# A change to a kernel

A Trainium2 kernel in raw Bass. Each change is traced through the code before it is run; then its result is given, and at the end why.

## The inputs

From the reference program:

~~~python
D_MODEL = 1024
BATCH = 1
SEQ = 512
DEPTH = 1
CHUNK = 64
EPS = 1e-6
ROPE_THETA = 10000.0
NEG_INF = -1e30
ATT_HEADS = 8
ATT_KV_HEADS = 2
ATT_HEAD_DIM = D_MODEL // ATT_HEADS
WINDOW = 128
WINDOW_CHUNKS = WINDOW // CHUNK
RET_HEADS = D_MODEL // 256
RET_QK_DIM = 256
RET_V_DIM = 512
PEER_HEADS = 8
N_KEYS = 128
N_EXPERTS = N_KEYS * N_KEYS
PEER_QUERY_DIM = 256
PEER_TOPK = 16
PEER_TOKEN_BLOCK = 128
PLE_DIM = 256
ATT_Q_W = ATT_HEADS * ATT_HEAD_DIM
ATT_KV_W = ATT_KV_HEADS * ATT_HEAD_DIM
RET_QK_W = RET_HEADS * RET_QK_DIM
RET_V_W = RET_HEADS * RET_V_DIM
IN_SPLITS = (ATT_Q_W, ATT_KV_W, ATT_KV_W, RET_QK_W, RET_QK_W, RET_V_W, RET_V_W, D_MODEL, D_MODEL)
IN_W = sum(IN_SPLITS)
kernel_name = "hybrid_swa_retention_peer_block"
_drawn_inputs = setup_inputs
def setup_inputs(seed: int = 0) -> dict:
    key = jax.random.key(seed)
    ks = jax.random.split(key, 20)
    f32 = jnp.float32
    nrm = lambda k, shape, scale: jax.random.normal(k, shape, f32) * scale
    gain = lambda k, shape: 1.0 + 0.02 * jax.random.normal(k, shape, f32)
    return {
        "x": nrm(ks[0], (BATCH, SEQ, D_MODEL), 1.0),
        "p": nrm(ks[1], (DEPTH, BATCH, SEQ, PLE_DIM), 1.0),
        "mix_norm": gain(ks[2], (DEPTH, D_MODEL)),
        "w_in": nrm(ks[3], (DEPTH, D_MODEL, IN_W), D_MODEL ** -0.5),
        "attn_sinks": nrm(ks[4], (DEPTH, ATT_HEADS), 1.0),
        "w_o_att": nrm(ks[5], (DEPTH, ATT_Q_W, D_MODEL), ATT_Q_W ** -0.5),
        "w_o_ret": nrm(ks[6], (DEPTH, RET_V_W, D_MODEL), RET_V_W ** -0.5),
        "w_out": nrm(ks[7], (DEPTH, D_MODEL, D_MODEL), D_MODEL ** -0.5),
        "ffn_norm": gain(ks[8], (DEPTH, D_MODEL)),
        "w_peer_query": nrm(ks[9], (DEPTH, D_MODEL, PEER_HEADS * PEER_QUERY_DIM), D_MODEL ** -0.5),
        "peer_sub_keys": nrm(ks[10], (DEPTH, 2, N_KEYS, PEER_QUERY_DIM // 2), (PEER_QUERY_DIM // 2) ** -0.5),
        "peer_down": nrm(ks[11], (DEPTH, N_EXPERTS, D_MODEL), D_MODEL ** -0.5),
        "peer_up": nrm(ks[12], (DEPTH, N_EXPERTS, D_MODEL), PEER_HEADS ** -0.5),
        "ple_norm": gain(ks[13], (DEPTH, D_MODEL)),
        "w_ple_gate": nrm(ks[14], (DEPTH, D_MODEL, D_MODEL), D_MODEL ** -0.5),
        "w_ple_proj": nrm(ks[15], (DEPTH, PLE_DIM, D_MODEL), PLE_DIM ** -0.5),
        "final_norm": gain(ks[16], (D_MODEL,)),
    }
def setup_inputs(seed=0):
    import zlib
    import numpy as np
    out = dict(_drawn_inputs(seed))
    spreads = {}
    factors = {'attn_sinks': 8.0, 'ple_norm': 38.508, 'final_norm': 8.173}
    for name, (base, spread) in spreads.items():
        noise = np.random.default_rng([zlib.crc32(name.encode()), seed]).standard_normal(out[name].shape)
        drawn = base * np.exp(spread * noise) if base else spread * noise
        out[name] = __import__('jax').numpy.asarray(drawn.astype(out[name].dtype))
    for name, factor in factors.items():
        out[name] = (out[name] * factor).astype(out[name].dtype)
    return out
~~~

## The kernel

This version passes the check below. Parts that the changes do not touch are left out, as marked.

~~~python
from contextlib import ExitStack
import numpy as np
import concourse.bass as bass
from concourse import mybir
F32 = mybir.dt.float32
F32R = mybir.dt.float32r
U32 = mybir.dt.uint32
ALU = mybir.AluOpType
ACT = mybir.ActivationFunctionType
AX_X = mybir.AxisListType.X
D, S, CHUNK, EPS = 1024, 512, 64, 1e-6
AH, AKV, ADH = 8, 2, 128
RH, RDK, RDV = 4, 256, 512
PH, NKEY, TOPK = 8, 128, 16
PLE = 256
NEG = -1e30
P = 128
KT = D // P
TT = S // P
# ... lines 20 to 26 left out
UW = 1024
RAW = 4
RING = 8
# ... lines 30 to 52 left out
UNITS = weight_units()
NU = len(UNITS)
UNIT = {k: n for n, k in enumerate(UNITS)}
DN0, UP0 = UNIT[("dn", 0)], UNIT[("up", 0)]
LEAD = 5
# ... lines 58 to 91 left out
for _k, _n in OUT.items():
# ... lines 93 to 97 left out
        _units = [LAST_UNIT[_k]]
    for _u in _units:
        USED_AT[_u] = _n
# ... lines 101 to 116 stand in the diff
        def sem(name):
            return ctx.enter_context(nc.semaphore(name))
        xT = sb("xT", [P, KT, S])
        raw = sb("raw", [P, RAW, UW])
        w_hi = sb("w_hi", [P, RING, UW], F32R)
        w_lo = sb("w_lo", [P, RING, UW], F32R)
        h_hi = sb("h_hi", [P, KT, S], F32R)
        h_lo = sb("h_lo", [P, KT, S], F32R)
        b_hi = sb("b_hi", [P, KT, S], F32R)
        b_lo = sb("b_lo", [P, KT, S], F32R)
        small = sb("small", [P, SMALL])
        ident, ones = small[:, 0:128], small[:, 128:256]
        iota = small[:, 256:384]
# ... lines 130 to 134 left out
        def cut(at, n):
            assert at + n <= SCRATCH, (at, n)
            return scr[:, at:at + n]
        def cut3(at, a, b):
            return cut(at, a * b).rearrange("p (a b) -> p a b", a=a)
        yacc = cut3(0, KT, S)
        tile2 = cut3(4096, 2, S)
        prod = cut(5120, S)
# ... lines 143 to 163 left out
        rope_a = cut3(13824, 2, S)
        mask = cut(12800, 1024).rearrange("p (t k) -> p t k", t=TT)
        k_swap, q_swap = cut3(9728, 2, S), cut3(11776, 2, S)
        smax, negmax, psum4, esink, rden = (misc[:, 48 + 4 * n:52 + 4 * n] for n in range(5))
        s12 = cut(5632, 4096).rearrange("p (m t k) -> p m t k", m=8, t=TT)
        taken = cut(11776, 1024).rearrange("p (t k) -> p t k", t=TT)
# ... lines 170 to 198 stand in the diff
        hi_done = sem("hi_done")
        lo_done = sem("lo_done")
        proj_done = sem("proj_done")
# ... lines 202 to 209 left out
        sq_ready, sq_used, ss_done = sem("sq_ready"), sem("sq_used"), sem("ss_done")
# ... lines 211 to 213 left out
        h_hi_ready, h_ready = sem("h_hi_ready"), sem("h_ready")
# ... lines 215 to 227 left out
        ks_done, s12_ready, s12_free = sem("ks_done"), sem("s12_ready"), sem("s12_free")
        top_ready, gexp_ready = sem("top_ready"), sem("gexp_ready")
        sel_ready, selT_done = sem("sel_ready"), sem("selT_done")
# ... lines 231 to 236 stand in the diff
        acts_landed = [sem("acts_landed0"), sem("acts_landed1")]
        wgt_ready, wgt_hi_ready, wgt_split = sem("wgt_ready"), sem("wgt_hi_ready"), sem("wgt_split")
        up_done, up_added = sem("up_done"), sem("up_added")
        p_hi_ready, p_split, pproj_ready = sem("p_hi_ready"), sem("p_split"), sem("pproj_ready")
# ... lines 241 to 244 left out
        w_rounds = w_d[0:NU // RAW * RAW].rearrange("(r s) p n -> s r p n", s=RAW)
        gate_quads = gate_d.rearrange("g p (i b n) -> b i p g n", b=2, n=JQ * TG)
        act_quads = act_d.rearrange("(i b a) p n -> b i p a n", b=2, a=2)
        gate_pairs = gate_d.rearrange("(i b) p n -> b i p n", b=2)
# ... lines 249 to 256 stand in the diff
            eng.wait_ge(proj_done, OUT[key] + 1)
        def wait_used(eng, u):
            kind, e = UNITS[u]
            if kind == "dn":
                eng.wait_ge(z_done, e + 1)
            elif kind == "up":
                eng.wait_ge(up_done, e + 1)
# ... lines 264 to 268 left out
        def _(sp):
            sp.dma_start(raw[:, 0, :], w_d[0]).then_inc(landed[0], 16)
            sp.dma_start(small[:, :], small_d).then_inc(small_landed, 16)
            for i in range(KT // 2):
                sp.dma_start(xT[:, 2 * i:2 * i + 2, :], xT_d[:, 2 * i:2 * i + 2, :]).then_inc(x_landed[i], 16)
            for s in range(1, RAW):
                sp.dma_start(raw[:, s, :], w_d[s]).then_inc(landed[s], 16)
# ... lines 276 to 279 left out
            for u in range(NU // RAW * RAW, NU):
                sp.wait_ge(lo_done, u - RAW + 1)
                sp.dma_start(raw[:, u % RAW, :], w_d[u]).then_inc(landed[u % RAW], 16)
            for k in range(KT):
                sp.wait_ge(final_ready, k + 1)
                sp.dma_start(out_d[:, k, :], final[:, k, :]).then_inc(stored, 16)
            sp.wait_ge(stored, 16 * KT)
        @block.gpsimd
        def _(pool):
# ... lines 289 to 301 stand in the diff
            tiles = [4]
            def upper(u, u_mod):
                s = u_mod % RAW
                sc.wait_ge(landed[s], 4 * (u - s) + 16)
                if isinstance(u, int) and u >= RING:
                    wait_used(sc, u - RING)
                nc.scalar.activation(w_hi[:, u_mod, :], raw[:, s, :], ACT.Copy).then_inc(hi_done, 1)
# ... lines 309 to 316 left out
            def to_tile(key, func):
                src = output(key)
# ... lines 319 to 326 left out
            def swap_halves(r, dst):
                z = tile2[:, (tiles[0] - 1) % 2, :]
                for half in range(2):
                    at = slice(64 * half, 64 * half + 64)
                    other = slice(64 - 64 * half, 128 - 64 * half)
                    sc.dma_start(dst[at, r % 2, :], z[other]).then_inc(swapped[r % 2], 16)
            def square(r, k):
# ... lines 334 to 337 left out
                dst = sq[:, k % 2, :] if k else ssum
                nc.scalar.activation(dst, xT[:, k, :], ACT.Square).then_inc(sq_ready, 1)
# ... lines 340 to 345 left out
            def norm_upper(r, k):
                sc.wait_ge(normed_ready, KT * r + k + 1)
                nc.scalar.activation(h_hi[:, k, :], normed[:, k % 2, :], ACT.Copy).then_inc(h_hi_ready, 1)
# ... lines 349 to 356 left out
            sc.dma_start(rope_r[:, :, :], rope_r_d).then_inc(rope_r_landed, 16)
            for i in range(2):
                sc.dma_start(decay[:, i, :], decay_d[i]).then_inc(decay_landed[i], 16)
# ... lines 360 to 363 left out
            def transposed_upper(i, cs):
                for c in cs:
                    sc.wait_ge(tr_done, 4 * i + c + 1)
                    nc.scalar.activation(b_hi[:, c, :], bank[:, 6 + c % 2, :], ACT.Copy).then_inc(b_hi_ready, 1)
            for i in range(RH):
                if i > 0:
# ... lines 370 to 373 left out
                    if i + 1 < RH:
                        sc.wait_ge(rs_ready, 4 * i)
                        sc.dma_start(decay[:, (i + 1) % 2, :], decay_d[i + 1]).then_inc(decay_landed[(i + 1) % 2], 16)
                for t in range(TT):
                    src = output(("rv", i, t))
                    if i > 0 and t == 0:
                        sc.wait_ge(y_done, TT * i)
                    nc.scalar.activation(r_v_hi[:, t, :], src, ACT.Copy).then_inc(rv_hi_ready, 1)
                    if i > 0 and t == 0:
                        transposed_upper(i - 1, (2, 3))
                for t in range(TT):
                    src = output(("rg", i, t))
                    nc.scalar.activation(r_g[:, t, :], src, ACT.Silu).then_inc(rg_ready, 1)
# ... lines 387 to 390 left out
            sc.dma_start(rope_a[:, :, :], rope_a_d).then_inc(rope_a_landed, 16)
# ... lines 392 to 394 left out
            for t in range(TT):
                src = output(("av", t))
                nc.scalar.activation(a_v[:, t, :], src[:, 0:AKV * ADH], ACT.Copy).then_inc(av_ready, 1)
# ... lines 398 to 402 left out
            sc.dma_start(mask, mask_d).then_inc(mask_landed, 16)
            for m in range(1, KT - 2):
                to_tile(("gr", m), ACT.Sigmoid)
            for i in range(AH + 4):
# ... lines 407 to 418 left out
                if 0 <= i - 3 < AH:
# ... lines 420 to 423 left out
                    nc.scalar.activation(a_pT.rearrange("p t b q -> p (t b q)"),
                                         bank[:, 5:7, :].rearrange("p a b -> p (a b)"), ACT.Copy).then_inc(pT_ready, 1)
                if 0 <= i - 4 < AH:
# ... lines 427 to 430 left out
                    nc.scalar.activation(b_hi[:, h, :], bank[:, 7, :], ACT.Copy).then_inc(b_hi_ready, 1)
            for m in range(1, KT):
                to_tile(("ga", m), ACT.Sigmoid)
            for m in range(KT):
                sc.wait_ge(yacc_ready, RH * KT + m + 1)
                nc.scalar.activation(h_hi[:, m, :], yacc[:, m, :], ACT.Copy).then_inc(h_hi_ready, 1)
                run_ahead(UNIT[("ga", KT - 1)] + 4 + m)
            for m in range(KT):
                run_ahead(UNIT[("out", m)] + 4)
# ... lines 440 to 445 stand in the diff
                    sc.wait_ge(s12_free, m - 7)
                nc.scalar.activation(s12[:, m % 8].rearrange("p t k -> p (t k)"), bank[:, 2 + m % 2, :],
                                     ACT.Copy).then_inc(s12_ready, 1)
# ... lines 449 to 458 left out
            sc.wait_ge(qp_ready, RAW_Q)
            for m in range(RAW_Q, 2 * PH):
                src = output(("pq", m))
                sc.wait_ge(ks_done, m - 1)
                nc.scalar.activation(tile2[:, m % 2, :], src, ACT.Copy).then_inc(qp_ready, 1)
# ... lines 464 to 468 left out
            def gelu(i, c):
                e = STEP * i + c
                u = DN0 + LEAD + e
                if isinstance(i, int) and i == 0:
                    upper(u, u % RING)
                else:
                    sc.wait_ge(z_done, e - (RING - LEAD - 1))
                    upper(u, (DN0 + LEAD + c) % RING)
# ... lines 477 to 483 stand in the diff
                        act_written[c // 2 % 2], 16)
            def stage_gates(j, q):
                b, t = q // (TG // 4), 4 * (q % (TG // 4))
                if t == 0 and not isinstance(j, int):
                    sc.wait_ge(gate_written[b], 16 * j)
                sc.wait_ge(oh_used, 16 * j + (q + 1))
                nc.scalar.activation(stage[:, b, :, t:t + 4].rearrange("p j t -> p t j"), scattered(q),
                                     ACT.Copy).then_inc(stage_ready, 1)
            def store_gates(j, b):
                sc.wait_ge(stage_ready, 16 * j + 8 * (b + 1))
                sc.dma_start(gate_pairs[b][j], stage[:, b].rearrange("p j t -> p (j t)")).then_inc(gate_written[b], 16)
            def gelu_turn(i):
                for c in range(STEP):
                    gelu(i, c)
            def read_back(i, b):
                sc.dma_start(gates[:, b].rearrange("p g j t -> p g (j t)"), gate_quads[b][i]).then_inc(gate_landed[b], 16)
                for par in range(2):
                    sc.wait_ge(act_written[par], 32 * i + 16 * (b + 1))
                sc.dma_start(acts[:, b].rearrange("p (a j) t -> p a (j t)", a=2), act_quads[b][i]).then_inc(acts_landed[b], 16)
            def gate_turn(j):
                for c in range(STEP):
                    stage_gates(j, 2 * c)
                    gelu(j + (FIRST_Z + 1), c)
                    stage_gates(j, 2 * c + 1)
                    if c == 1 and not isinstance(j, int):
                        store_gates(j - 1, 1)
# ... lines 510 to 535 stand in the diff
                    e = STEP * i + c
                    if isinstance(i, int):
                        upper(UP0 + LEAD + e, (UP0 + LEAD + e) % RING)
                    else:
                        sc.wait_ge(up_done, e - (RING - LEAD - 1))
                        upper(UP0 + LEAD + e, (UP0 + LEAD + c) % RING)
                    if not last or c + AHEAD < STEP:
                        weight_upper(e + AHEAD, (c + AHEAD) % STEP)
                    if not last and c % JQ == JQ - 1:
                        sc.wait_ge(wgt_ready, e + 1)
                        read_back(i + 1, c // JQ)
            for c in range(STEP):
                if c == STEP - 1:
                    for e in range(AHEAD):
                        weight_upper(e, e)
                gelu(NKEY // STEP - 1, c)
                if c == 2:
                    for b in range(2):
# ... lines 554 to 569 stand in the diff
                sc.wait_ge(up_added, k + 1)
                gained_upper(2, k, h_hi)
# ... lines 572 to 587 left out
        def _(pe):
            def mm3(out, a_hi, a_lo, c_hi, c_lo, first, last):
                nc.tensor.matmul(out, a_hi, c_hi, start=first, stop=False)
                nc.tensor.matmul(out, a_hi, c_lo, start=False, stop=False)
                return nc.tensor.matmul(out, a_lo, c_hi, start=False, stop=last)
# ... lines 593 to 646 left out
            def retention_out(i):
                pe.wait_ge(b_ready, 4 * (i + 1))
                for m in range(KT):
                    columns(("wor", i, m), b_hi, b_lo, kt=4, u=UNIT[("wor", 4 * i + m // 2)],
                            at=P * (m % 2), width=2 * P)
# ... lines 652 to 747 left out
            def key_scores(m):
                pe.wait_ge(qp_ready, m + 1)
                if m >= 2:
                    pe.wait_ge(s12_ready, m - 1)
# ... lines 752 to 755 left out
            for m in range(2 * PH):
                if m < RAW_Q:
                    columns(("pq", m), b_hi, b_lo, tiles=(u_ready, KT) if m == 0 else None,
# ... lines 759 to 764 stand in the diff
                    key_scores(m - 1)
            key_scores(2 * PH - 1)
            def down(i, c, halfway=None):
                e = STEP * i + c
                pe.wait_ge(lo_done, e + (DN0 + 1))
                if isinstance(i, int) and i == 0 and c < 2:
                    pe.wait_ge(proj_free[c], (OUT[("pp", 0)] + 1 - c) // 2)
                else:
                    pe.wait_ge(act_ready, e - 1)
                s = (DN0 + c) % RING
# ... lines 775 to 790 stand in the diff
                                               start=n == 1, stop=n == 2)
                ins.then_inc(oh_used, 1)
            def scatter_turn(j):
                for c in range(STEP):
                    down(j + (FIRST_Z + 1), c, halfway=lambda: scatter(j, 2 * c))
                    scatter(j, 2 * c + 1)
            down_turn(0)
            with pe.Fori(1, FIRST_Z) as i:
# ... lines 799 to 814 stand in the diff
                pe.wait_ge(wgt_split, e + 1)
# ... lines 816 to 826 stand in the diff
                    up(i, c)
            up_turn(0)
# ... lines 829 to 835 stand in the diff
                        width=4 * P)
            for m in range(KT):
                embed(m)
            for m in range(KT):
                columns(("pg", m), h_hi, h_lo, tiles=(u_ready, 2 * KT) if m == 0 else None,
# ... lines 841 to 846 left out
        def _(ve):
            steps = [0]
            tiles = [0]
            def step(ins):
                steps[0] += 1
                ins.then_inc(dve_step, 1)
                ve.wait_ge(dve_step, steps[0])
            counts = {}
            def mark(ins, signal):
                counts[signal.name] = counts.get(signal.name, 0) + 1
                ins.then_inc(signal, 1)
                ve.wait_ge(signal, counts[signal.name])
            tt, ts, stt = nc.vector.tensor_tensor, nc.vector.tensor_scalar, nc.vector.scalar_tensor_tensor
            def gained_lower(r, k, lo, hi):
                ve.wait_ge(u_hi_ready, KT * r + k + 1)
                stt(out=lo[:, k, :], in0=xT[:, k, :], scalar=gains[:, r, k:k + 1], in1=hi[:, k, :].bitcast(F32),
                    op0=ALU.mult, op1=ALU.subtract).then_inc(u_ready, 1)
            def add_square(r, k):
                if k > 0:
                    ve.wait_ge(sq_ready, KT * r + k + 1)
                    if k > 1:
                        ve.wait_ge(sq_used, (KT - 1) * r + k - 1)
                    tt(ssum, ssum, sq[:, k % 2, :], ALU.add).then_inc(sq_used, 1)
# ... lines 870 to 945 left out
            for i in range(RH):
# ... lines 947 to 959 left out
                for j in range(TT):
                    ve.wait_ge(rs_done, TT * i + j + 1)
                    n = S - P * j
                    at = slice(S_AT[j], S_AT[j] + n)
# ... lines 964 to 1040 left out
            def scaled_query(m):
                key = ("pq", m)
                wait_output(ve, key)
                if m >= 2:
# ... lines 1045 to 1102 stand in the diff
                return x[:, :, j, q // quads, c:c + 4].unsqueeze(3).to_broadcast([P, 2, 4, P])
# ... lines 1104 to 1155 stand in the diff
                add_square(2, m)
            norm_scale(2)
            for m in range(KT):
                key = ("pg", m)
                wait_output(ve, key)
                mark(tt(tile2[:, tiles[0] % 2, :], proj_bank(key), rrms, ALU.mult), scaled_ready)
# ... lines 1162 to 1168 stand in the diff
            for k in range(KT):
                stt(out=final[:, k, :], in0=xT[:, k, :], scalar=gains[:, 3, k:k + 1], in1=rrms,
                    op0=ALU.mult, op1=ALU.mult).then_inc(final_ready, 1)
def constants():
    f = np.float32
# ... lines 1174 to 1195 left out
def kernel(**inputs):
# ... lines 1197 to 1217 left out
    for n, (kind, i) in enumerate(UNITS):
# ... lines 1219 to 1223 left out
    sinks = np.broadcast_to(a["attn_sinks"][0], (P, AH))
    sub_keys = a["peer_sub_keys"][0].transpose(2, 0, 1).reshape(P, 2 * NKEY)
    small = np.ascontiguousarray(np.concatenate([fixed, gains, sinks, sub_keys], 1))
    nc = bacc.Bacc("TRN2", target_bir_lowering=False, num_devices=1, dynamic_dma_scratch_size=1024)
# ... lines 1228 to 1233 stand in the diff
    block_program(nc, *args)
    r = run_bass_kernel_spmd(nc, [arrays], core_ids=[0])
    return r.results[0]["outT"].transpose(2, 1, 0).reshape(1, S, D)
~~~

## The check

Each version is built for the chip and then run in the instruction-level simulator with its race detector on. The run must end, and the outputs must be finite and agree with the reference within bounds. A version can fail by a data race, a semaphore race, a deadlock, NaN or inf, wrong values, a read of memory that it has not written, or a refusal by the build. The simulator fills memory that was never written with NaN and refuses most reads of bytes that still belong to an earlier tile.

## Change 1, to the kernel above

~~~diff
--- before.py
+++ after.py
@@ -101,16 +101,43 @@
 S_AT = [sum(S - P * i for i in range(j)) for j in range(TT)]
 SMALL = 3 * P + 4 * KT + AH + 2 * NKEY
 SCRATCH = 15104
+TD = S - P
+TDT = TD // P
 TG = 32
-NTG = S // TG
+NTG = TD // TG
 JQ = 4
 STEP = 8
-FIRST_Z = 6
+FIRST_Z = 8
 AHEAD = 2
 RAW_Q = 4
-def block_program(nc, xT_d, w_d, small_d, rope_r_d, decay_d, rope_a_d, mask_d, pT_d, out_d):
+NPAIR = PH * TOPK
+U_SLOTS = 4
+V_SLOTS = 6
+DOTS_HEAD = TOPK
+PLAIN_HEADS = 4
+DOTS_EARLY = (PH - PLAIN_HEADS + 1) * DOTS_HEAD
+DOTS_TURN = 6
+DOTS_LATE = DOTS_EARLY + DOTS_TURN * (NTG // 2)
+DOT_QUADS = (1, 4, 6, 9, 11, 14)
+AXPY_LAG = 8
+def fetch_down_at(n):
+    if n < DOTS_EARLY:
+        return DN0 + 6 + 3 * n // 4
+    if n < DOTS_LATE:
+        j, r = divmod(n - DOTS_EARLY, DOTS_TURN)
+        return DN0 + STEP * (FIRST_Z + 1 + j) - 6 + 4 * r // 3
+    return DN0 + NKEY - 14 + n - DOTS_LATE
+def up_unit_of(n):
+    return 15 * n // 16
+FETCH_DOWN, FETCH_UP, ADD_UP_AT = {}, {}, {}
+for _n in range(NPAIR):
+    FETCH_DOWN.setdefault(fetch_down_at(_n), []).append(_n)
+    FETCH_UP.setdefault(UP0 + LEAD + up_unit_of(_n), []).append(_n)
+    ADD_UP_AT.setdefault(up_unit_of(_n) + AXPY_LAG, []).append(_n)
+def block_program(nc, xT_d, w_d, small_d, rope_r_d, decay_d, rope_a_d, mask_d, pT_d, down_d, up_d, out_d):
     gate_d = nc.dram_tensor("gate_scratch", (NTG, P, NKEY * TG), F32, kind="Internal").ap()
-    act_d = nc.dram_tensor("act_scratch", (NKEY // 2, P, 2 * S), F32, kind="Internal").ap()
+    act_d = nc.dram_tensor("act_scratch", (NKEY // 2, P, 2 * TD), F32, kind="Internal").ap()
+    x_d = nc.dram_tensor("x_scratch", (P, KT, S), F32, kind="Internal").ap()
     with ExitStack() as ctx:
         def sb(name, shape, dt=F32):
             return ctx.enter_context(nc.sbuf_tensor(name, shape, dt))
@@ -170,29 +197,35 @@
         cand = cut(0, 1024).rearrange("p (t k) -> p t k", t=TT)
         val = cut(9728, 1024).rearrange("p (t m k) -> p t m k", t=TT, m=2 * PH)
         idx = cut(10752, 1024).bitcast(U32).rearrange("p (t m k) -> p t m k", t=TT, m=2 * PH)
-        idxf = cut(5632, 1024).rearrange("p (t m k) -> p t m k", t=TT, m=2 * PH)
         top = cut(2048, 512).rearrange("p (t h k) -> p t h k", t=TT, h=PH)
         pos = cut(2560, 512).bitcast(U32).rearrange("p (t h k) -> p t h k", t=TT, h=PH)
-        posu = cut(3072, 512).bitcast(U32).rearrange("p (t h k) -> p t h k", t=TT, h=PH)
-        posf = cut(3584, 512).rearrange("p (t h k) -> p t h k", t=TT, h=PH)
-        pick = cut(0, 2048).rearrange("p (h k j) -> p h k j", h=PH, k=TOPK)
-        row_s = cut(6656, 512).rearrange("p (t n) -> p t n", t=TT)
-        col_s = cut(7168, 512).rearrange("p (t n) -> p t n", t=TT)
-        gate_s = cut(7680, 512).rearrange("p (t n) -> p t n", t=TT)
+        posu = cut(3072, 128).bitcast(U32).rearrange("p (t a k) -> p t a k", t=TT, a=2)
+        posf = cut(3200, 128).rearrange("p (t a k) -> p t a k", t=TT, a=2)
+        idxf = cut(3328, 128).rearrange("p (t a k) -> p t a k", t=TT, a=2)
+        sel_s = cut(1024, 1024).rearrange("p (a t n) -> p a t n", a=2, t=TT)
+        gate_s = cut(3584, 512).rearrange("p (t n) -> p t n", t=TT)
+        expert_of = cut(14592, NPAIR).bitcast(U32)
+        dots, gate_sparse, act_sparse = cut(14720, NPAIR), cut(14848, NPAIR), cut(14976, NPAIR)
+        u_ring = xT.rearrange("p k t -> p (k t)").rearrange("p (r n) -> p r n", r=U_SLOTS)
+        v_ring = cut3(6912, V_SLOTS, D)
+        def v_slot(n):
+            return v_ring[:, n % V_SLOTS, :]
         gsum = misc[:, 72:104]
         stage = cut(0, 8192).rearrange("p (b j t) -> p b j t", b=2, t=TG)
-        gate_hi = b_lo[:, 7, :]
-        gate_lo = cut3(8192, TT, P)
+        gate_hi = b_lo[:, 7, 0:TD]
+        gate_lo = cut3(8192, TDT, P)
+        keysT = cut3(8704, 2, TD)
         onehots = [b[:, 0:6, :].rearrange("p a n -> p (a n)").rearrange("p (b n q k) -> p b n q k", b=2, q=4, n=3)
                    for b in (b_hi, b_lo)]
         def onehot(q, x, n):
             return onehots[q // 2 % 2][:, q % 2, n, x, :]
-        act = cut3(13056, 4, S)
-        gates = cut(0, 4096).rearrange("p (b g j t) -> p b g j t", b=2, g=NTG, j=JQ)
-        acts = cut(4096, 4096).rearrange("p (b j t) -> p b j t", b=2, j=JQ)
-        wgt = cut3(8192, 2, S)
+        act = cut3(13056, 4, TD)
+        gates = cut(0, 8 * TD).rearrange("p (b g j t) -> p b g j t", b=2, g=NTG, j=JQ)
+        acts = cut(8 * TD, 8 * TD).rearrange("p (b j t) -> p b j t", b=2, j=JQ)
+        wgt = cut3(16 * TD, 2, TD)
         pT = cut3(10240, 2, S)
-        pproj = cut3(0, KT, S)
+        y_tok = cut3(0, TT, D)
+        pproj = [cut(at, S) for at in (*range(5632, 8704, S), *range(9728, 10752, S))]
         final = cut3(0, KT, S)
         bank = ctx.enter_context(nc.psum_tensor("bank", [P, 8, 512], F32))
         landed = [sem(f"landed{i}") for i in range(RAW)]
@@ -231,6 +264,13 @@
         oh_compared, oh_ready, oh_used = sem("oh_compared"), sem("oh_ready"), sem("oh_used")
         stage_ready = sem("stage_ready")
         gate_written = [sem("gate_written0"), sem("gate_written1")]
+        x_spilled, x_back = sem("x_spilled"), sem("x_back")
+        htok_done, expert_ready, dot_done = sem("htok_done"), sem("expert_ready"), sem("dot_done")
+        u_landed = [sem(f"u_landed{i}") for i in range(U_SLOTS)]
+        v_landed = [sem(f"v_landed{i}") for i in range(V_SLOTS)]
+        keysT_ready, dots_gelu, act_sparse_ready = sem("keysT_ready"), sem("dots_gelu"), sem("act_sparse_ready")
+        axpy_done, up_tile_done = sem("axpy_done"), sem("up_tile_done")
+        y_act_ready, y_dve_ready, yT_done = sem("y_act_ready"), sem("y_dve_ready"), sem("yT_done")
         z_done, act_ready = sem("z_done"), sem("act_ready")
         act_written = [sem("act_written0"), sem("act_written1")]
         gate_landed = [sem("gate_landed0"), sem("gate_landed1")]
@@ -249,8 +289,14 @@
         act_pairs = act_d.rearrange("(i a) p n -> a i p n", a=STEP // 2)
         def scattered(q):
             return bank[:, 2 + q % 2, :].rearrange("p (t j) -> p t j", t=4)
-        keys_T = bank[:, 4:6, :].rearrange("p n (i b c) -> p n i b c", i=NTG // 2, b=2)
-        gates_T = bank[:, 6:8, :].rearrange("p n (i b c) -> p n i b c", i=NTG // 2, b=2)
+        keys_T = keysT.rearrange("p n (i b c) -> p n i b c", i=NTG // 2, b=2)
+        gates_T = bank[:, 6:8, 0:TD].rearrange("p n (i b c) -> p n i b c", i=NTG // 2, b=2)
+        iota_p = bank[:, 6, TD:S]
+        pick = bank[:, 7, :].rearrange("p (a k j) -> p a k j", a=2, k=TOPK)
+        h_tok = bank[:, 4:6, :].rearrange("p b n -> p (b n)")
+        y_sparse = bank[:, 4:6, :].rearrange("p b n -> p (b n)")
+        UP_BANKS = ((6, 7), (2, 3), (0, 1))
+        YT_BANKS = (6, 7, 2, 3, 4, 5, 6, 7)
         def proj_bank(key):
             return bank[:, OUT[key] % 2, :]
         def wait_output(eng, key):
@@ -289,13 +335,36 @@
             def lower(s):
                 return nc.gpsimd.tensor_tensor(w_lo[:, s, :], raw[:, s % RAW, :], w_hi[:, s, :].bitcast(F32),
                                                ALU.subtract)
-            with pool.Fori(0, NU // RING) as r:
+            first = min(FETCH_DOWN) // RING
+            with pool.Fori(0, first) as r:
                 for s in range(RING):
                     pool.wait_ge(hi_done, RING * r + (s + 1))
                     lower(s).then_inc(lo_done, 1)
-            for u in range(NU // RING * RING, NU):
+            for u in range(first * RING, NU):
                 pool.wait_ge(hi_done, u + 1)
                 lower(u % RING).then_inc(lo_done, 1)
+                for n in FETCH_DOWN.get(u, ()):
+                    if n == 0:
+                        pool.wait_ge(x_spilled, 16)
+                        pool.wait_ge(sq_ready, 2 * KT)
+                        pool.wait_ge(h_ready, 3 * KT)
+                    if n % TOPK == 0:
+                        pool.wait_ge(expert_ready, n // TOPK + 1)
+                    if n >= U_SLOTS:
+                        pool.wait_ge(dot_done, n - U_SLOTS + 1)
+                    pool.indirect_dma_start(u_ring[:, n % U_SLOTS, :], None, down_d,
+                                            bass.IndirectOffsetOnAxis(ap=expert_of[:, n:n + 1], axis=0)
+                                            ).then_inc(u_landed[n % U_SLOTS], 16)
+                for n in FETCH_UP.get(u, ()):
+                    if n == 0:
+                        for b in range(2):
+                            pool.wait_ge(gate_written[b], 16 * (NTG // 2))
+                        pool.wait_ge(p_split, 2)
+                    if n >= V_SLOTS:
+                        pool.wait_ge(axpy_done, n - V_SLOTS + 1)
+                    pool.indirect_dma_start(v_slot(n), None, up_d,
+                                            bass.IndirectOffsetOnAxis(ap=expert_of[:, n:n + 1], axis=0)
+                                            ).then_inc(v_landed[n % V_SLOTS], 16)
         @block.scalar
         def _(sc):
             ahead = [0]
@@ -440,6 +509,7 @@
                 sc.wait_ge(x_ready, m + 1)
                 gained_upper(1, m, b_hi)
                 square(1, m)
+            sc.dma_start(x_d, xT[:, :, :]).then_inc(x_spilled, 16)
             def key_scores(m):
                 sc.wait_ge(ks_done, m + 1)
                 if m >= 8:
@@ -477,7 +547,7 @@
                 sc.wait_ge(z_done, e + 1)
                 if c % 2 == 0 and not (isinstance(i, int) and STEP * i + c < 4):
                     sc.wait_ge(act_written[c // 2 % 2], 32 * i + 16 * (c // 4))
-                nc.scalar.activation(act[:, c % 4, :], bank[:, c % 2, :], ACT.Gelu_apprx_tanh).then_inc(act_ready, 1)
+                nc.scalar.activation(act[:, c % 4, :], bank[:, c % 2, 0:TD], ACT.Gelu_apprx_tanh).then_inc(act_ready, 1)
                 if c % 2 == 1:
                     sc.wait_ge(act_ready, e + 1)
                     sc.dma_start(act_pairs[c // 2][i], act[:, c % 4 - 1:c % 4 + 1, :].rearrange("p a t -> p (a t)")).then_inc(
@@ -510,26 +580,32 @@
                     if c == 5:
                         store_gates(j, 0)
             gelu_turn(0)
-            gelu_turn(1)
+            with sc.Fori(1, FIRST_Z - 1) as i:
+                gelu_turn(i)
             sc.wait_ge(top_ready, 1)
             nc.scalar.activation(gate_s.rearrange("p t n -> p (t n)"), gate_s.rearrange("p t n -> p (t n)"),
                                  ACT.Exp).then_inc(gexp_ready, 1)
-            with sc.Fori(2, FIRST_Z + 1) as i:
-                gelu_turn(i)
+            gelu_turn(FIRST_Z - 1)
+            for c in range(STEP):
+                gelu(FIRST_Z, c)
+                if c == 1:
+                    sc.wait_ge(selT_done, 1)
+                    for n in range(2):
+                        nc.scalar.activation(keysT[:, n, :], bank[:, 2 + n, 0:TD], ACT.Copy).then_inc(keysT_ready, 1)
             gate_turn(0)
             sc.dma_start(pT[:, :, :], pT_d).then_inc(p_landed, 16)
             with sc.Fori(1, NTG // 2) as j:
                 gate_turn(j)
             store_gates(NTG // 2 - 1, 1)
             sc.wait_ge(p_landed, 16)
-            sc.wait_ge(oh_used, S // 4)
+            sc.wait_ge(oh_used, TD // 4)
             for k in range(2):
                 nc.scalar.activation(b_hi[:, 6 + k, :], pT[:, k, :], ACT.Copy).then_inc(p_hi_ready, 1)
             def weight_upper(e, c):
                 sc.wait_ge(wgt_ready, e + 1)
                 if not isinstance(e, int) or e >= 4:
                     sc.wait_ge(up_done, e - 3)
-                nc.scalar.activation(b_hi[:, c % 4, :], wgt[:, c % 2, :], ACT.Copy).then_inc(wgt_hi_ready, 1)
+                nc.scalar.activation(b_hi[:, c % 4, 0:TD], wgt[:, c % 2, :], ACT.Copy).then_inc(wgt_hi_ready, 1)
             def up_turn(i):
                 last = isinstance(i, int) and i > 0
                 for c in range(STEP):
@@ -554,16 +630,28 @@
                         sc.wait_ge(gate_written[b], 16 * (NTG // 2))
                     read_back(0, 0)
                     read_back(0, 1)
+            sc.wait_ge(dot_done, NPAIR)
+            nc.scalar.activation(dots, dots, ACT.Gelu_apprx_tanh).then_inc(dots_gelu, 1)
             up_turn(0)
+            sc.dma_start(xT[:, :, :], x_d).then_inc(x_back, 16)
             with sc.Fori(1, NKEY // STEP - 1) as i:
                 up_turn(i)
             up_turn(NKEY // STEP - 1)
             ahead[0] = UP0 + NKEY + LEAD
+            def evict(t, b, at):
+                nc.scalar.activation(y_tok[:, t, at], bank[:, b, :], ACT.Copy).then_inc(y_act_ready, 1)
+            sc.wait_ge(wgt_ready, NKEY)
+            sc.wait_ge(axpy_done, NPAIR)
+            evict(TDT, 4, slice(0, 512))
+            for t in range(TDT):
+                if t < TDT - 1:
+                    sc.wait_ge(up_tile_done, t + 1)
+                else:
+                    sc.wait_ge(up_done, NKEY)
+                evict(t, UP_BANKS[t][0], slice(0, 512))
             def embed(m):
                 src = output(("pp", m))
-                if m == 0:
-                    sc.wait_ge(wgt_ready, NKEY)
-                nc.scalar.activation(pproj[:, m, :], src, ACT.Copy).then_inc(pproj_ready, 1)
+                nc.scalar.activation(pproj[m], src, ACT.Copy).then_inc(pproj_ready, 1)
                 sc.wait_ge(pproj_ready, m + 1)
                 sc.sem_inc(free_of(("pp", m)), 1)
             for k in range(KT):
@@ -759,6 +847,12 @@
                             spread_at=1 if m == 1 else None)
                 else:
                     columns(("pq", m), h_hi, h_lo, tiles=(h_ready, 2 * KT) if m == RAW_Q else None)
+                if m == RAW_Q:
+                    for k in range(KT):
+                        for n, h in enumerate((h_hi, h_lo)):
+                            ins = nc.tensor.matmul(h_tok[:, P * k:P * k + P], h[:, k, TD:S].bitcast(F32), ident,
+                                                   start=n == 0, stop=n == 1)
+                    ins.then_inc(htok_done, 1)
                 if m == 0:
                     add_up(1)
                 else:
@@ -775,16 +869,18 @@
                 for k in range(KT):
                     if k == KT // 2 and halfway is not None:
                         halfway()
-                    ins = mm3(bank[:, c % 2, :], w_hi[:, s, P * k:P * k + P], w_lo[:, s, P * k:P * k + P],
-                              h_hi[:, k, :], h_lo[:, k, :], k == 0, k == KT - 1)
+                    ins = mm3(bank[:, c % 2, 0:TD], w_hi[:, s, P * k:P * k + P], w_lo[:, s, P * k:P * k + P],
+                              h_hi[:, k, 0:TD], h_lo[:, k, 0:TD], k == 0, k == KT - 1)
                 ins.then_inc(z_done, 1)
             def down_turn(i):
                 for c in range(STEP):
                     down(i, c)
             def scatter(j, q):
                 pe.wait_ge(oh_ready, 16 * j + (q + 1))
-                if not (isinstance(j, int) and q < 2):
+                if not (isinstance(j, int) and 16 * j + q < 2):
                     pe.wait_ge(stage_ready, 16 * j + (q - 1))
+                else:
+                    pe.wait_ge(keysT_ready, 2)
                 for x in range(4):
                     for n in (1, 2):
                         ins = nc.tensor.matmul(scattered(q)[:, x, :], onehot(q, x, 0), onehot(q, x, n),
@@ -799,16 +895,17 @@
                 down_turn(i)
             pe.wait_ge(s12_ready, 2 * PH)
             pe.wait_ge(sel_ready, 1)
-            for n, src in enumerate((row_s, col_s, gate_hi.bitcast(F32).rearrange("p (t n) -> p t n", t=TT), gate_lo)):
-                for t in range(TT):
-                    ins = nc.tensor.transpose(bank[:, 4 + n, P * t:P * t + P], src[:, t, :], ident)
+            for b, src in ((2, sel_s[:, 0]), (3, sel_s[:, 1]),
+                           (6, gate_hi.bitcast(F32).rearrange("p (t n) -> p t n", t=TDT)), (7, gate_lo)):
+                for t in range(TDT):
+                    ins = nc.tensor.transpose(bank[:, b, P * t:P * t + P], src[:, t, :], ident)
             ins.then_inc(selT_done, 1)
             down_turn(FIRST_Z)
             scatter_turn(0)
             with pe.Fori(1, NTG // 2) as j:
                 scatter_turn(j)
             down_turn(NKEY // STEP - 1)
-            pe.wait_ge(stage_ready, S // 4)
+            pe.wait_ge(stage_ready, TD // 4)
             def up(i, c):
                 e = STEP * i + c
                 pe.wait_ge(lo_done, e + (UP0 + 1))
@@ -816,11 +913,15 @@
                 first = isinstance(i, int) and i == 0 and c == 0
                 last = isinstance(i, int) and i > 0 and c == STEP - 1
                 s = (UP0 + c) % RING
-                for m in [*range(2, KT), 0, 1]:
-                    if first and m == 0:
-                        pe.wait_ge(act_ready, NKEY)
-                    ins = mm3(bank[:, m, :], w_hi[:, s, P * m:P * m + P], w_lo[:, s, P * m:P * m + P],
-                              b_hi[:, c % 4, :], b_lo[:, c % 4, :], first, last)
+                for t in range(TDT):
+                    a = slice(P * t, P * t + P)
+                    for n, b in enumerate(UP_BANKS[t]):
+                        if first and b == 0:
+                            pe.wait_ge(act_ready, NKEY)
+                        ins = mm3(bank[:, b, :], b_hi[:, c % 4, a], b_lo[:, c % 4, a],
+                                  w_hi[:, s, 512 * n:512 * n + 512], w_lo[:, s, 512 * n:512 * n + 512], first, last)
+                    if last and t < TDT - 1:
+                        ins.then_inc(up_tile_done, 1)
                 ins.then_inc(up_done, 1)
             def up_turn(i):
                 for c in range(STEP):
@@ -829,7 +930,14 @@
             with pe.Fori(1, NKEY // STEP - 1) as i:
                 up_turn(i)
             up_turn(NKEY // STEP - 1)
-            pe.wait_ge(up_added, 2)
+            pe.wait_ge(y_act_ready, TT)
+            pe.wait_ge(y_dve_ready, TT)
+            for k in range(KT):
+                if k >= 6:
+                    pe.wait_ge(up_added, k - 5)
+                for t in range(TT):
+                    ins = nc.tensor.transpose(bank[:, YT_BANKS[k], P * t:P * t + P], y_tok[:, t, P * k:P * k + P], ident)
+                ins.then_inc(yT_done, 1)
             pe.wait_ge(p_split, 2)
             def embed(m):
                 columns(("pp", m), b_hi[:, 6:8], b_lo[:, 4:6], kt=2, u=UNIT[("pp", m // 4)], at=P * (m % 4),
@@ -1045,58 +1153,85 @@
                     ve.wait_ge(ks_done, m - 1)
                 mark(tt(tile2[:, m % 2, :], proj_bank(key), rrms, ALU.mult), qp_ready)
                 ve.sem_inc(free_of(key), 1)
+            step(nc.vector.tensor_copy(iota_p, iota))
             norm_scale(1)
             scaled_query(0)
             norm(1, {2: lambda: scaled_query(1), 6: lambda: scaled_query(2)})
             scaled_query(RAW_Q - 1)
-            def together(instructions):
+            done = [0]
+            def dot():
+                n = done[0]
+                done[0] += 1
+                if n == 0:
+                    ve.wait_ge(htok_done, 1)
+                ve.wait_ge(u_landed[n % U_SLOTS], 16 * (n // U_SLOTS + 1))
+                row = u_ring[:, n % U_SLOTS, :]
+                stt(out=row, in0=row, scalar=1.0, in1=h_tok, op0=ALU.mult, op1=ALU.mult,
+                    accum_out=dots[:, n:n + 1]).then_inc(dot_done, 1)
+            def together(instructions, more=False):
                 for ins in instructions:
                     steps[0] += 1
                     ins().then_inc(dve_step, 1)
+                if more:
+                    dot()
                 ve.wait_ge(dve_step, steps[0])
-            def best(lists):
+            def best(lists, more=False):
                 def each(f):
-                    together([lambda a=a: f(*a) for a in lists])
+                    together([lambda a=a: f(*a) for a in lists], more)
                 each(lambda src, rest, v, p: nc.vector.max(v[:, 0:8], src))
                 each(lambda src, rest, v, p: nc.vector.max_index(p[:, 0:8], v[:, 0:8], src))
                 each(lambda src, rest, v, p: nc.vector.match_replace(rest, v[:, 0:8], src, LOWEST))
                 each(lambda src, rest, v, p: nc.vector.max(v[:, 8:16], rest))
                 each(lambda src, rest, v, p: nc.vector.max_index(p[:, 8:16], v[:, 8:16], rest))
+            def decode(h):
+                together([lambda: ts(posu[:, :, 0, :], pos[:, :, h, :], 4, None, ALU.logical_shift_right),
+                          lambda: ts(posu[:, :, 1, :], pos[:, :, h, :], TOPK - 1, None, ALU.bitwise_and),
+                          lambda: nc.vector.tensor_copy(idxf, idx[:, :, 2 * h:2 * h + 2, :])])
+                step(nc.vector.tensor_copy(posf, posu))
+                at = slice(TOPK * h, TOPK * h + TOPK)
+                for t in (TT - 1, *range(TDT)):
+                    step(tt(pick, posf[:, t].unsqueeze(3).to_broadcast([P, 2, TOPK, TOPK]),
+                            iota_p[:, 0:TOPK].unsqueeze(1).unsqueeze(1).to_broadcast([P, 2, TOPK, TOPK]), ALU.is_equal))
+                    step(tt(pick, pick, idxf[:, t].unsqueeze(2).to_broadcast([P, 2, TOPK, TOPK]), ALU.mult))
+                    step(nc.vector.tensor_reduce(sel_s[:, :, t, at], pick, AX_X, ALU.add))
+                    if t == TT - 1:
+                        mark(stt(out=expert_of[:, at], in0=sel_s[:, 0, t, at], scalar=float(NKEY), in1=sel_s[:, 1, t, at],
+                                 op0=ALU.mult, op1=ALU.add), expert_ready)
             for m in range(2 * PH):
+                if m >= 2 * PLAIN_HEADS and m % 2 == 0:
+                    decode(m - 2 * PLAIN_HEADS)
+                    if m < 2 * PH - 2:
+                        decode(m - 2 * PLAIN_HEADS + 1)
                 ve.wait_ge(s12_ready, m + 1)
-                best([(s12[:, m % 8, t, :], taken[:, t, 0:P], val[:, t, m, :], idx[:, t, m, :]) for t in range(TT)])
+                best([(s12[:, m % 8, t, :], taken[:, t, 0:P], val[:, t, m, :], idx[:, t, m, :]) for t in range(TT)],
+                     m >= 2 * PLAIN_HEADS)
                 ve.sem_inc(s12_free, 1)
                 if m % 2 == 1:
                     h = m // 2
                     together([lambda t=t: tt(cand[:, t, :].rearrange("p (a b) -> p a b", a=TOPK),
                                              val[:, t, m - 1, :].unsqueeze(2).to_broadcast([P, TOPK, TOPK]),
                                              val[:, t, m, :].unsqueeze(1).to_broadcast([P, TOPK, TOPK]), ALU.add)
-                              for t in range(TT)])
-                    best([(cand[:, t, :], taken[:, t, :], top[:, t, h, :], pos[:, t, h, :]) for t in range(TT)])
+                              for t in range(TT)], h >= PLAIN_HEADS)
+                    best([(cand[:, t, :], taken[:, t, :], top[:, t, h, :], pos[:, t, h, :]) for t in range(TT)],
+                         h >= PLAIN_HEADS)
+            decode(PH - 1)
+            def next_dots(n):
+                for _ in range(n):
+                    dot()
             g4 = gate_s.rearrange("p t (h k) -> p (t h) k", h=PH)
             top3 = top.rearrange("p t h k -> p (t h) k")
-            ve.wait_ge(s12_ready, 2 * PH)
             mark(tt(g4, top3, top3[:, :, 0:1].to_broadcast([P, TT * PH, TOPK]), ALU.subtract), top_ready)
-            step(nc.vector.tensor_copy(idxf, idx))
+            next_dots(DOTS_HEAD)
             ve.wait_ge(gexp_ready, 1)
             step(nc.vector.tensor_reduce(gsum, g4, AX_X, ALU.add))
             step(nc.vector.reciprocal(gsum, gsum))
             step(tt(g4, g4, gsum.unsqueeze(2).to_broadcast([P, TT * PH, TOPK]), ALU.mult))
-            for half, dst in ((0, row_s), (1, col_s)):
-                if half == 0:
-                    step(ts(posu, pos, 4, None, ALU.logical_shift_right))
-                else:
-                    step(ts(posu, pos, TOPK - 1, None, ALU.bitwise_and))
-                step(nc.vector.tensor_copy(posf, posu))
-                for t in range(TT):
-                    step(tt(pick, posf[:, t].unsqueeze(3).to_broadcast([P, PH, TOPK, TOPK]),
-                            iota[:, 0:TOPK].unsqueeze(1).unsqueeze(1).to_broadcast([P, PH, TOPK, TOPK]), ALU.is_equal))
-                    step(tt(pick, pick, idxf[:, t, half::2, :].unsqueeze(2).to_broadcast([P, PH, TOPK, TOPK]), ALU.mult))
-                    step(nc.vector.tensor_reduce(dst[:, t].rearrange("p (h k) -> p h k", h=PH), pick, AX_X, ALU.add))
-            step(nc.vector.tensor_copy(gate_hi, gate_s.rearrange("p t n -> p (t n)")))
-            mark(tt(gate_lo.rearrange("p t n -> p (t n)"), gate_s.rearrange("p t n -> p (t n)"), gate_hi.bitcast(F32),
-                    ALU.subtract), sel_ready)
+            step(nc.vector.tensor_copy(gate_hi, gate_s[:, 0:TDT].rearrange("p t n -> p (t n)")))
+            step(nc.vector.tensor_copy(gate_sparse, gate_s[:, TDT, :]))
+            mark(tt(gate_lo.rearrange("p t n -> p (t n)"), gate_s[:, 0:TDT].rearrange("p t n -> p (t n)"),
+                    gate_hi.bitcast(F32), ALU.subtract), sel_ready)
             ve.wait_ge(selT_done, 1)
+            ve.wait_ge(keysT_ready, 2)
             quads = TG // 4
             def four(x, j, q):
                 c = 4 * (q % quads)
@@ -1104,52 +1239,74 @@
             def compare(j, q):
                 if not (isinstance(j, int) and 16 * j + q < 4):
                     ve.wait_ge(oh_used, 16 * j + (q - 3))
-                tt(onehot(q, slice(0, 4), slice(0, 3, 2)), iota.unsqueeze(1).unsqueeze(1).to_broadcast([P, 2, 4, P]),
+                tt(onehot(q, slice(0, 4), slice(0, 3, 2)), iota_p.unsqueeze(1).unsqueeze(1).to_broadcast([P, 2, 4, P]),
                    four(keys_T, j, q), ALU.is_equal).then_inc(oh_compared, 1)
             def times_gate(j, q):
                 ve.wait_ge(oh_compared, 16 * j + (q + 1))
                 col = onehot(q, slice(0, 4), 2).bitcast(F32).unsqueeze(1).to_broadcast([P, 2, 4, P])
                 tt(onehot(q, slice(0, 4), slice(1, 3)), col, four(gates_T, j, q), ALU.mult).then_inc(oh_ready, 1)
             def one_hots(j):
-                last = isinstance(j, int) and j > 0
+                last = j == NTG // 2 - 1
                 for q in range(2 * quads):
                     if q + 1 < 2 * quads:
                         compare(j, q + 1)
                     elif not last:
                         compare(j + 1, 0)
                     times_gate(j, q)
+                    if q in DOT_QUADS:
+                        dot()
             compare(0, 0)
-            one_hots(0)
-            with ve.Fori(1, NTG // 2 - 1) as j:
+            for j in range(NTG // 2):
                 one_hots(j)
-            one_hots(NTG // 2 - 1)
-            ve.wait_ge(oh_used, S // 4)
+            next_dots(NPAIR - DOTS_LATE)
+            ve.wait_ge(oh_used, TD // 4)
             for k in range(2):
                 ve.wait_ge(p_hi_ready, k + 1)
                 mark(tt(b_lo[:, 4 + k, :], pT[:, k, :], b_hi[:, 6 + k, :].bitcast(F32), ALU.subtract), p_split)
-            def weigh(i, c):
+            ve.wait_ge(dots_gelu, 1)
+            mark(tt(act_sparse, dots, gate_sparse, ALU.mult), act_sparse_ready)
+            def axpy(n):
+                ve.wait_ge(v_landed[n % V_SLOTS], 16 * (n // V_SLOTS + 1))
+                a = act_sparse[:, n:n + 1]
+                if n == 0:
+                    ins = ts(y_sparse, v_slot(n), a, None, ALU.mult)
+                else:
+                    ve.wait_ge(axpy_done, n)
+                    ins = stt(out=y_sparse, in0=v_slot(n), scalar=a, in1=y_sparse, op0=ALU.mult, op1=ALU.add)
+                ins.then_inc(axpy_done, 1)
+            def weigh(e):
+                i, c = divmod(e, STEP)
                 b = c // JQ
+                if e >= 2:
+                    ve.wait_ge(wgt_split, e - 1)
                 if c % JQ == 0:
                     ve.wait_ge(gate_landed[b], 16 * i + 16)
                     ve.wait_ge(acts_landed[b], 16 * i + 16)
                 tt(wgt[:, c % 2, :].rearrange("p (g t) -> p g t", g=NTG),
                    acts[:, b, c % JQ, :].rearrange("p (g t) -> p g t", g=NTG),
                    gates[:, b, :, c % JQ, :], ALU.mult).then_inc(wgt_ready, 1)
-                ve.wait_ge(wgt_hi_ready, STEP * i + (c + 1))
-                tt(b_lo[:, c % 4, :], wgt[:, c % 2, :], b_hi[:, c % 4, :].bitcast(F32),
+                for n in ADD_UP_AT.get(e, ()):
+                    axpy(n)
+                ve.wait_ge(wgt_hi_ready, e + 1)
+                tt(b_lo[:, c % 4, 0:TD], wgt[:, c % 2, :], b_hi[:, c % 4, 0:TD].bitcast(F32),
                    ALU.subtract).then_inc(wgt_split, 1)
-            def weigh_turn(i):
-                for c in range(STEP):
-                    if not (isinstance(i, int) and c < 2):
-                        ve.wait_ge(wgt_split, STEP * i + (c - 1))
-                    weigh(i, c)
-            weigh_turn(0)
-            with ve.Fori(1, NKEY // STEP) as i:
-                weigh_turn(i)
-            ve.wait_ge(up_done, NKEY)
+            for e in range(NKEY):
+                weigh(e)
+            def evict(t, b, at):
+                nc.vector.tensor_copy(y_tok[:, t, at], bank[:, b, :]).then_inc(y_dve_ready, 1)
+            ve.wait_ge(axpy_done, NPAIR)
+            evict(TDT, 5, slice(512, 1024))
+            for t in range(TDT):
+                if t < TDT - 1:
+                    ve.wait_ge(up_tile_done, t + 1)
+                else:
+                    ve.wait_ge(up_done, NKEY)
+                evict(t, UP_BANKS[t][1], slice(512, 1024))
+            ve.wait_ge(x_back, 16)
             for m in range(KT + 2):
                 if m < KT:
-                    tt(xT[:, m, :], bank[:, m, :], xT[:, m, :], ALU.add).then_inc(up_added, 1)
+                    ve.wait_ge(yT_done, m + 1)
+                    tt(xT[:, m, :], bank[:, YT_BANKS[m], :], xT[:, m, :], ALU.add).then_inc(up_added, 1)
                 if m > 1:
                     gained_lower(2, m - 2, h_lo, h_hi)
             for m in range(KT):
@@ -1162,7 +1319,7 @@
                 ve.sem_inc(free_of(key), 1)
                 z = next_tile()
                 ve.wait_ge(pproj_ready, m + 1)
-                step(tt(prod, z, pproj[:, m, :], ALU.mult))
+                step(tt(prod, z, pproj[m], ALU.mult))
                 mark(tt(xT[:, m, :], xT[:, m, :], prod, ALU.add), x_ready)
                 add_square(3, m)
             norm_scale(3)
@@ -1228,6 +1385,7 @@
     arrays = {
         "x_cols": to_columns(a["x"][0], KT), "weights": weights, "small_in": small, "rope_r": rope_r,
         "decay": decay, "rope_a": rope_a, "mask": mask, "p_cols": to_columns(a["p"][0, 0], 2),
+        "peer_down": np.ascontiguousarray(a["peer_down"][0]), "peer_up": np.ascontiguousarray(a["peer_up"][0]),
     }
     args = [nc.dram_tensor(k, v.shape, F32, kind="ExternalInput").ap() for k, v in arrays.items()]
     args.append(nc.dram_tensor("outT", (P, KT, S), F32, kind="ExternalOutput").ap())
~~~

### Trace

1. Hunks in order.
 - Constants: TD=384, TDT=3, NTG=12, FIRST_Z=8, fetch tables; `act_d` shrinks, `x_d` is new.
 - Scratch: `sel_s`, `gate_s`, `expert_of`, `dots`, `gate_sparse`, `act_sparse`, `v_ring`, `keysT`; `u_ring` lies on `xT`.
 - Semaphores: spill, landing, dot, axpy, eviction and transpose signals.
 - Views: `iota_p` (bank 6, columns 384:512), `pick` (bank 7), `h_tok` and `y_sparse` (banks 4, 5), UP_BANKS, YT_BANKS.
 - Pool: partly unrolled lowering with indirect gathers.
 - Scalar: spill, Exp before turn 7, `keysT` copies, gelu of `dots`, `x_back`, evictions, `pproj` as a list.
 - PE: `h_tok` matmuls, narrower down, key transposes to banks 2 and 3, token-major up, y transposes.
 - Vector: `iota_p` copy, `dot`, `decode`, unrolled one_hots and weigh, axpy, evictions, final add.
 - Host: `peer_down` and `peer_up` become inputs.

2. Scratch sums. `act` is 13056 to 14592, `expert_of` to 14720, `dots` to 14848, `gate_sparse` to 14976, `act_sparse` to 15104 = SCRATCH. `gates` is 0 to 3072, `acts` to 6144, `wgt` to 6912, `v_ring` to 13056. These meet without overlap. SBUF does not grow.

3. Do any Vector instructions take two PSUM tensors? The Trainium skill's PSUM page says the second would read as zeros. `dot` has `in0=row` in SBUF and `in1=h_tok` in PSUM. `decode` pairs `posf` with `iota_p`, then `pick` with `idxf`. `compare` pairs `iota_p` with `keys_T`, now SBUF. `axpy` pairs `v_slot(n)` with `y_sparse`. One PSUM tensor each.

4. Does `u_ring` overwrite `xT` too early? Fetch 0 waits `x_spilled` 16, `sq_ready` 16 and `h_ready` 24. These cover the spill's read, Scalar's gained uppers and squares of round 1, and Vector's norm work queued before the last `h_ready`. Each later slot waits `dot_done` n-3. The spill follows waits on every `x_ready`, so it stores finished values.

5. Dot counts. Each of heads 4 to 7 runs 5+5+1+5=16 dots, making 64; `next_dots(16)` makes 80 = DOTS_EARLY. Six turns of six make 116, and the tail of 12 makes 128. `decode` runs 0,1 at m=8; 2,3 at m=10; 4,5 at m=12; 6 at m=14; 7 at the end. Dots 0..15 at m=8 need `expert_ready` 1, already marked. Decode 4 uses head 4, finished at m=9.

6. Can the early gathers stall? Scalar's `key_scores(15)` needs `s12_free` 8, given by m=0..7, which run no dots, so Scalar reaches the down turns. Fetch 63 is at DN0+53, whose upper runs in gelu e=48, before Scalar's `top_ready` wait ahead of turn 7. Fetch 79 is at DN0+65, e=60, inside turn 7. PE waits `sel_ready` only after turn 7. No cycle here.

7. Middle fetches. n=85 at DN0+72 waits `dot_done` 82, so dot 81 at j=0, q=4, after `compare(0,5)` waiting `oh_used` 2. That is scatter(0,1), after down e=72, which needs unit DN0+72 lowered; `lower` is issued before the fetch. n=91 at DN0+80 needs dot 87 and `oh_used` 18, after down e=80, likewise lowered. n=119 at DN0+117 needs dot 115 and scatter(5,11), after e=117. The pattern holds to the last turn.

8. Banks 2 and 3: the key transposes follow `s12_ready` 16; Scalar copies `keysT` after `selT_done`; scatter q=0,1 waits `keysT_ready` 2. In bank 6 the gate transposes fill columns 0:384, and a first matmul clears bits, not data, so `iota_p` survives. Whether a left-out norm sum uses bank 6 is not visible.

9. The switch to up turns: how does Scalar hand over to Vector? Vector, after `p_split`, has this order:
 `ve.wait_ge(dots_gelu, 1)`, then `mark(tt(act_sparse, dots, gate_sparse, ALU.mult), act_sparse_ready)`, then `for e in range(NKEY): weigh(e)`.
 Only `weigh` increments `wgt_ready`, so `wgt_ready` is 0 until `dots_gelu` is 1.
 The sole increment of `dots_gelu` on the page is on Scalar: `nc.scalar.activation(dots, dots, ACT.Gelu_apprx_tanh).then_inc(dots_gelu, 1)`. It stands at the indentation of `up_turn(0)`, after the closing loop `for c in range(STEP)`.

10. That loop, by hand, for turn 15. c=0, 1: gelu e=120, 121. c=2: gelu e=122, waits on `gate_written` 96, `read_back(0, 0)` and `read_back(0, 1)`. c=3..6: gelu e=123..126. c=7: `if c == STEP - 1: for e in range(AHEAD): weight_upper(e, e)`, ahead of gelu e=127. `weight_upper(0, 0)` begins with `sc.wait_ge(wgt_ready, e + 1)`, that is `wgt_ready` ≥ 1.
 So Scalar, in its c=7 trip, waits for weigh(0). Vector, before weigh(0), waits for the gelu of `dots`, which Scalar issues only after c=7. Each sits in front of the other's signal in its own program order.

11. Could another path break the cycle? `wgt_ready` starts at zero and its only printed increment is in `weigh`; `weigh(0)` is reached only past the `dots_gelu` wait. Every earlier Vector instruction can finish: the last dots need fetch 127 at DN0+125, whose upper comes in gelu e=120, so `dot_done` does reach 128. `p_hi_ready` comes before turn 15 on Scalar. Both engines therefore arrive at the two waits, on every schedule. Before the change, `weigh_turn(0)` directly followed `p_split`, with no Scalar gelu between. PE then stalls too, since up e=0 waits `wgt_split` 1.

12. Remaining places, briefly. Gather of `up_d` n=0 waits `gate_written` 96 and `p_split` 2, covering `stage`, `keysT` and `pT` under `v_ring`. Once running, fetch n with k=15n//16 waits on axpy(n-6) at e of at most k+3, which needs weight_upper(k+2), issued in Scalar step k: no second cycle. The `xT` reload follows `dot_done` 128. Evictions wait `up_tile_done` or `up_done` and `axpy_done` 128.

13. Weighing. Operands, scratch and early gathers close. The certain fault is the circular wait of Scalar on `wgt_ready` 1 and Vector on `dots_gelu` 1, at the end of the down phase. No race or wrong read was found ahead of it, though the hidden norm bank stays unseen. The forecast is a deadlock.

Verdict before the run: it deadlocks (chance of passing: 3 in 100).

### Result

The version deadlocked.

~~~text
DeadlockException: Deadlock detected!
simulate(): machine quiescent with 45 timeline(s) still parked — deadlock:
  core 0 I-13236: parked on SemWait { wait: SyncWait { sync_type: semaphore, id: 191, ant_name: Some("dots_gelu"), wait_mode: sem_ge_imm, wait_value: Some(1), wait_reg: None }, receive_overhead_ns: 7 }
  core 0 I-14399: parked on SemWait { wait: SyncWait { sync_type: semaphore, id: 105, ant_name: Some("lo_done"), wait_mode: sem_ge_reg, wait_value: None, wait_reg: Some("SP_tmp_68") }, receive_overhead_ns: 0 }
  core 0 I-3440: parked on SemWait { wait: SyncWait { sync_type: semaphore, id: 206, ant_name: Some("wgt_ready"), wait_mode: sem_ge_imm, wait_value: Some(1), wait_reg: None }, receive_overhead_ns: 8 }
  core 0 I-940: parked on SemWait { wait: SyncWait { sync_type: semaphore, id: 104, ant_name: Some("hi_done"), wait_mode: sem_ge_imm, wait_value: Some(257), wait_reg: None }, receive_overhead_ns: 35 }
  core 0 I-9446: parked on SemWait { wait: SyncWait { sync_type: semaphore, id: 208, ant_name: Some("wgt_split"), wait_mode: sem_ge_imm, wait_value: Some(1), wait_reg: None }, receive_overhead_ns: 29 }
[cut]
~~~

## Trying a fix

Steps 9 to 11 found it: I-13236 on `dots_gelu` 1 is Vector's wait, I-3440 on `wgt_ready` 1 is Scalar's `weight_upper(0, 0)`. The cut message fits. Scalar's gelu of `dots` must precede `weight_upper`, yet follow e=120, which feeds fetch 127.

~~~diff
--- before.py
+++ after.py
@@ -623,4 +623,6 @@
             for c in range(STEP):
                 if c == STEP - 1:
+                    sc.wait_ge(dot_done, NPAIR)
+                    nc.scalar.activation(dots, dots, ACT.Gelu_apprx_tanh).then_inc(dots_gelu, 1)
                     for e in range(AHEAD):
                         weight_upper(e, e)
@@ -631,6 +633,4 @@
                     read_back(0, 0)
                     read_back(0, 1)
-            sc.wait_ge(dot_done, NPAIR)
-            nc.scalar.activation(dots, dots, ACT.Gelu_apprx_tanh).then_inc(dots_gelu, 1)
             up_turn(0)
             sc.dma_start(xT[:, :, :], x_d).then_inc(x_back, 16)
~~~

At c=7 Scalar has issued the upper of DN0+125 at e=120, so fetch 127 and dot 128 need nothing later from Scalar. Vector then gets `dots_gelu` and reaches `weigh(0)`. The `x_back` reload still follows `dot_done` 128, and no space changes. The up phase now runs for the first time: `axpy`, the evictions, the y transposes and the `pproj` slots may hide a second fault, particularly against left-out scratch such as `sq` and `ssum`. Chance of passing: 80 in 100.

The patched version passed the check.

The pass confirms that moving the Gelu ahead of `weight_upper(0, 0)` cures the deadlock in the simulator; the patched version was not run on a chip. The forecast's "dot 128" should read dot 127: the dots run 0 to 127. By the printed order, the wait for `dot_done` and the Gelu placed directly after `gelu` e=120 would serve too (not run). The worry over `sq` and `ssum` rested on left-out lines.

## Why change 1 failed

The deciding rule comes from the code: two engines deadlock when, in each one's program order, the signal that the other awaits stands behind its own wait. Before the change the first weighing waited, after `p_split`, only for read-backs that Scalar issues at c=2, ahead of its wait for `wgt_ready`, so that wait could be met. A chip would hang too (not run): the Trainium skill's hang page names unsatisfiable semaphore waits as a cause.

The trace in hindsight. The forecast was right, by the real cause. Steps 10 and 11 decided it: step 10 set the two program orders side by side, and step 11 showed that both engines reach their waits.

Step 5 is false in "Dots 0..15 at m=8": m = 8 runs five dots, 0 to 4, and m = 9 runs the other eleven, 5 to 15. The conclusion about `expert_ready` 1 stands.

Step 4's claim about Vector's norm work and step 8's hidden norm bank rest partly on left-out lines. The patched version leaves those lines alone and passes the check, which settles both doubts for the simulator.

To carry over. When a change adds a wait to one engine, find the awaited signal in the program order of the engine that gives it, and check that no wait ahead of that signal, such as one for prefetched work, needs, directly or through other engines, a signal that stands behind the new wait.
